# A change to a kernel

A Trainium2 kernel in raw Bass. Each change is traced through the code before it is run; then its result is given, and at the end why.

## The inputs

From the reference program:

~~~python
D_MODEL = 1024
BATCH = 1
SEQ = 512
DEPTH = 2
HEAD_DIM = 64
N_GROUP_HEADS = 4
GROUP_WIDTH = N_GROUP_HEADS * HEAD_DIM
MIX_WIDTH = 4 * GROUP_WIDTH
MLA_Q_RANK = 256
MLA_KV_RANK = 128
MLA_NOPE = 64
MLA_ROPE = 32
MLA_V = 64
SWA_KV_HEADS = 2
SWA_WINDOW = 128
IDX_HEADS = 8
IDX_DIM = 32
DSA_TOPK = 256
FOX_HEADS = 4
D_FF = 4 * D_MODEL
ROPE_THETA = 10000.0
Q_BLOCK = 128
EPS = 1e-6
IN_SPLITS = (
    MLA_Q_RANK, MLA_KV_RANK, MLA_ROPE,
    GROUP_WIDTH, SWA_KV_HEADS * HEAD_DIM, SWA_KV_HEADS * HEAD_DIM,
    GROUP_WIDTH, GROUP_WIDTH, GROUP_WIDTH, IDX_HEADS * IDX_DIM, IDX_DIM, IDX_HEADS,
    GROUP_WIDTH, GROUP_WIDTH, GROUP_WIDTH, FOX_HEADS,
)
IN_WIDTH = sum(IN_SPLITS)
DEPTH_2 = 1
DN_HEADS = 8
DN_DK = 128
DN_DV = 128
DN_QK_WIDTH = DN_HEADS * DN_DK
DN_WIDTH = DN_HEADS * DN_DV
CONV_K = 4
CHUNK = 64
DIL_CONFIGS = ((128, 1), (512, 4), (2048, 16))
HEADS_PER_GROUP = 4
ATTN_HEADS = HEADS_PER_GROUP * len(DIL_CONFIGS)
ATTN_HEAD_DIM = 64
def setup_inputs(seed=0):
    out = dict(first_inputs(seed))
    for name, value in second_inputs(seed + 1).items():
        if name != "x":
            out[name + "_2"] = value
    return out
def setup_inputs(seed=0):
    import zlib
    import numpy as np
    out = dict(_drawn_inputs(seed))
    spreads = {}
    factors = {'mla_q_norm': 8.0,
     'mla_kv_norm': 5.834,
     'swa_sinks': 8.0,
     'fox_b_f': 2.816,
     'norm_w_2': 6.739,
     'ada_b_2': 7.878,
     'a_log_2': 2.984,
     'dn_norm_w_2': 8.0,
     'final_norm_w_2': 2.79}
    for name, (base, spread) in spreads.items():
        noise = np.random.default_rng([zlib.crc32(name.encode()), seed]).standard_normal(out[name].shape)
        drawn = base * np.exp(spread * noise) if base else spread * noise
        out[name] = __import__('jax').numpy.asarray(drawn.astype(out[name].dtype))
    for name, factor in factors.items():
        out[name] = (out[name] * factor).astype(out[name].dtype)
    return out
~~~

## The kernel

This version passes the check below. Parts that the changes do not touch are left out, as marked.

~~~python
import itertools
from contextlib import ExitStack, contextmanager
import numpy as np
import concourse.bass as bass
from concourse import mybir
F32 = mybir.dt.float32
F32R = mybir.dt.float32r
BF16 = mybir.dt.bfloat16
ACT = mybir.ActivationFunctionType
ALU = mybir.AluOpType
AX_X = mybir.AxisListType.X
P = 128
S = 512
D = 1024
T = S // P
KD = D // P
DEPTH = 2
# ... lines 18 to 31 left out
VALUES_W = V_MLA + 256
def tok(name):
    return PLACE[name]
QA, KA, BQ, BK, CQ, CK, QI, KI, DQ, DK = 0, 4, 8, 10, 12, 14, 16, 18, 19, 21
# ... lines 36 to 40 left out
SPLIT_RING = 3
SLOT = 1056
PAIR_SLOT = 1088
class Chain:
    def __init__(self, eng, sem):
        self.eng, self.sem, self.n = eng, sem, 0
# ... lines 47 to 51 left out
    for _ in range(n):
        pe.matmul(bank[:, 0:P], ident_half[:], ident_half[:], start=True, stop=True)
class WeightRing:
    def __init__(self, nc, ctx):
        self.buf = ctx.enter_context(nc.sbuf_tensor("weight_ring", [P, RING, SLOT], F32))
        self.pairs = ctx.enter_context(nc.sbuf_tensor("weight_pairs", [P, SPLIT_RING, 2, PAIR_SLOT], F32R))
        self.landed = [ctx.enter_context(nc.semaphore(f"weights_landed_{i}")) for i in range(RING)]
        self.rounded = ctx.enter_context(nc.semaphore("weights_rounded"))
        self.split = ctx.enter_context(nc.semaphore("weights_split"))
# ... lines 61 to 109 left out
    def sems(self):
# ... lines 111 to 116 left out
def stage(nc, names):
    with ExitStack() as ctx:
        sems = [ctx.enter_context(nc.semaphore(n)) for n in names.split()]
        yield sems
        clear(nc, sems)
class Part:
    def __init__(self, nc, ctx):
        self.nc, self.ctx, self.block, self.made = nc, ctx, None, []
    def sems(self, prefix, names):
# ... lines 126 to 144 left out
def spread(ap, axis, n):
    ap = ap.unsqueeze(axis)
    shape = list(ap.shape)
    shape[axis] = n
    return ap.broadcast_to(shape)
Q_NORM, KV_NORM, PER_LAYER = 0, 2, 4
def opening(nc, sb, psum, weights, x, operand, small, a):
    ident = sb("ident", [P, P])
# ... lines 153 to 155 left out
    ident_half = sb("ident_half", [P, P], BF16)
# ... lines 157 to 159 left out
    sinks = sb("sinks", [P, DEPTH, 4])
# ... lines 161 to 167 left out
    with ExitStack() as ctx:
        early = ctx.enter_context(nc.sbuf_tensor("early_root", [P, 1], F32))
        window = ctx.enter_context(nc.sbuf_tensor("window", [P, 2 * P], F32))
# ... lines 171 to 174 left out
        with stage(nc, TAIL_SEMS + " filled cleared masked formed gains_landed vectors_landed others_landed "
                   "vectors_turned stored halved x_landed_0 x_landed_1 x_landed_2 x_landed_3") as sems, nc.Block() as block:
            filled, cleared, masked, formed, gains_landed, vectors_landed, others_landed, vectors_turned, stored, halved = sems[-14:-4]
# ... lines 178 to 246 left out
            def _(act):
                act.wait_ge(filled, 2)
                act.activation(early[:], eps[:], ACT.Sqrt)
                for t in range(T):
                    act.wait_ge(x_landed[t], 16)
                    norm.square(act, t)
                    norm.root(act, t)
                for t in range(T - 1):
                    norm.high(act, t)
                weights.high(act, 1 - SPLIT_RING)
                norm.high(act, T - 1)
                act.wait_ge(stored, 1)
                act.activation(silu_c[:], cols[:, 8:16], ACT.Silu)
            @block.tensor
            def _(pe):
                pe.wait_ge(masked, 1)
                pe.wait_ge(halved, 1)
                keep_busy(pe, psum[:, 7, :], ident_half, 40)
                for t in range(T):
                    norm.turn(pe, t)
                    if t < T - 1:
                        keep_busy(pe, psum[:, 7, :], ident_half, 12)
                pe.wait_ge(norm.low_rows, 2)
                pe.wait_ge(gains_landed, 16 * 2 * DEPTH)
                n = DEPTH * PER_LAYER
                pe.transpose(psum[:, 0, 0:n], gain_rows[:], ident[0:n, 0:n]).then_inc(vectors_turned, 1)
                pe.wait_ge(vectors_landed, 16 * 5)
                pe.transpose(psum[:, 1, 0:64], vec_rows[:], ident[0:64, 0:64])
                pe.transpose(psum[:, 1, 64:160], conv_rows[:], ident[0:96, 0:96]).then_inc(vectors_turned, 1)
                pe.wait_ge(norm.low_rows, 4)
                keep_busy(pe, psum[:, 2, :], ident_half, 60)
            @block.gpsimd
            def _(pool):
                own = Chain(pool, masked)
                pool.wait_ge(filled, 1)
                own(pool.affine_select(out=ident[:], in_=ident[:], compare_op=ALU.not_equal, fill=1.0, base=0,
                                       pattern=[[-1, P]], channel_multiplier=1))
                pool.wait_ge(filled, 4)
                own(pool.affine_select(out=causal[:], in_=causal[:], compare_op=ALU.is_ge, fill=MASKED, base=S - P,
                                       pattern=[[-1, S]], channel_multiplier=1))
                own(pool.affine_select(out=window[:], in_=window[:], compare_op=ALU.is_ge, fill=MASKED, base=P,
                                       pattern=[[-1, 2 * P]], channel_multiplier=1))
                own(pool.affine_select(out=window[:], in_=window[:], compare_op=ALU.is_gt, fill=MASKED, base=0,
                                       pattern=[[1, 2 * P]], channel_multiplier=-1))
    return ((ident, ones, causal, (ident_half, causal_half, window_half), gate_forms, eps),
            (gains, sinks, forget_bias), (cols, conv_cols, head_vecs, gate_row, silu_c))
TAIL_SEMS = ("gain_landed tile_done summed gated squared totalled rooted renormed squared_again rooted_again scaled turned "
             "high_rows low_rows tail_own")
class Norm:
    def __init__(self, psum, x, weights, ident, eps, small, work, operand, sems, again=None, ident_half=None):
        self.ident_half = ident_half
        self.SLOTS, self.TURNS = work.shape[1] - 1, 2
        self.psum, self.x, self.weights, self.ident, self.eps = psum, x, weights, ident, eps
        self.rows, self.gain, self.operand = work[:, 0:self.SLOTS, :], work[:, self.SLOTS, :], operand
        self.halves = [small[:, 0:4], small[:, 4:8]]
        self.total, self.root_of, self.rstd = small[:, 8:12], small[:, 12:16], small[:, 16:20]
# ... lines 303 to 399 left out
        psum, weights = self.psum, self.weights
# ... lines 401 to 407 left out
        psum, weights = self.psum, self.weights
# ... lines 409 to 438 left out
    def add(self, dve, c, t, end, gate=None):
# ... lines 440 to 494 left out
        if self.operand is not None:
            weights.high(act, end - SPLIT_RING + 1)
            self.high(act, T - 1)
class Job:
    def __init__(self, scores, width, mask, scale, values, sink=None, sinks=None):
# ... lines 500 to 516 stand in the diff
    def _(pe):
        def scores(p):
            pair = (2 * p, 2 * p + 1)
            if freed is not None and p < len(freed[1]):
                pe.wait_ge(freed[0], freed[1][p])
            for j in pair:
                if j >= SB:
                    pe.wait_ge(powered, j - SB + 1)
            for i in range(len(jobs[2 * p].scores)):
                for j in pair:
                    lhs, rhs = jobs[j].scores[i]
                    pe.matmul(psum[:, j % SB, 0:jobs[j].width], lhs, rhs, start=(i == 0), stop=False)
            for j in pair:
                first = jobs[j].width - jobs[j].mask.shape[1]
                pe.matmul(psum[:, j % SB, first:jobs[j].width], ident_half[:], jobs[j].mask, start=False,
# ... lines 532 to 538 stand in the diff
                    elif split_copies:
                        pe.wait_ge(copied_act, p)
                    else:
                        pe.wait_ge(copied_act, j - 1)
                for b in range(jobs[j].width // P):
                    mm = pe.transpose(psum[:, TB + j % 2, b * P:(b + 1) * P],
                                      probs[:, j % PB, b * P:(b + 1) * P], ident[:])
                mm.then_inc(turned, 1)
        def values(p):
# ... lines 548 to 578 stand in the diff
                    pe.wait_ge(sem, count_needed)
            if 0 <= p - VALUES < pairs:
                values(p - VALUES)
            if p == TURN:
                for sem, count_needed in turns_ready:
                    pe.wait_ge(sem, count_needed)
            if 0 <= p - TURN < pairs:
# ... lines 586 to 593 stand in the diff
        def largest(j):
            dve.wait_ge(scored, j + 1)
            dve.tensor_reduce(stats[:, 4, j:j + 1], psum[:, j % SB, 0:jobs[j].width], AX_X, ALU.max).then_inc(found, 1)
        def shift(j):
            job = jobs[j]
            dve.wait_ge(found, j + 1)
            if job.sink is None:
                dve.tensor_scalar(stats[:, 0, j:j + 1], stats[:, 4, j:j + 1], -job.scale, None,
                                  ALU.mult).then_inc(shifted, 1)
# ... lines 603 to 615 stand in the diff
            dve.wait_ge(turned, j + 1)
# ... lines 617 to 637 stand in the diff
            dve.tensor_tensor(low, psum[:, OUT + run % 2, :], high.bitcast(F32), ALU.subtract).then_inc(stored_low, 1)
        count, step, needed, picked = besides or (0, None, 0, None)
        n_besides = 0
        def beside(p, times):
            nonlocal n_besides
            for _ in range(times):
# ... lines 644 to 650 left out
        for p in range(pairs + STORE + 1):
            if count and p == needed:
                assert n_besides == count
                dve.wait_ge(besides_done, count)
            if p < pairs:
                largest(2 * p)
# ... lines 657 to 678 stand in the diff
            act.wait_ge(shifted, j + 1)
            if j >= PB:
                act.wait_ge(turned, j - PB + 1)
            act.activation(probs[:, j % PB, 0:job.width], psum[:, j % SB, 0:job.width], ACT.Exp,
                           bias=stats[:, 0, j:j + 1], scale=job.scale,
                           accum_out=stats[:, 1, j:j + 1]).then_inc(powered, 1)
        def copy(j):
            w = jobs[j].width
            act.wait_ge(turned, j + 1)
            if j >= 2:
# ... lines 689 to 695 stand in the diff
            if 0 <= p - TURN < pairs:
                copy(2 * (p - TURN))
                if not split_copies:
                    copy(2 * (p - TURN) + 1)
# ... lines 700 to 712 stand in the diff
        w = weights.take(pe)
        for kk in range(w[0].shape[1]):
            if written is not None:
                pe.wait_ge(written, k + 1)
            for t in range(T):
                tile = slice(t * P, (t + 1) * P)
# ... lines 719 to 723 left out
def product_by_channels(pe, psum, banks, weights, pair, chunks, written=None):
# ... lines 725 to 738 left out
def rows(w, k0, kk, c0, c1):
# ... lines 740 to 745 left out
class OutputProducts:
    def __init__(self, part, prefix, psum, x, weights, ident, ident_half, eps, small, work, lhs, per_half):
        self.per_half, self.weights, self.lhs, self.psum = per_half, weights, lhs, psum
        self.block = part.block
        self.tail = Residual(psum, x, weights, ident, eps, small, work, lhs, part.sems(prefix, TAIL_SEMS),
                             ident_half=ident_half)
        self.first = self.start = None
    def first_half(self, pe, stored_low, banks_freed):
        k, self.start = 0, self.weights.taken
        for i in range(self.per_half):
            w = self.weights.take(pe)
            for kk in range(w[0].shape[1]):
                if k == 0:
                    pe.wait_ge(*banks_freed)
                pe.wait_ge(stored_low, k + 1)
# ... lines 761 to 777 left out
        def _(sp):
            weights.send(sp, start + 1)
            sp.wait_ge(*rows_read)
            tail.load_gain(sp, gain_row)
            weights.send(sp, start + 2 * per_half - 1)
            tail.gain_loaded(sp)
        @self.block.tensor
        def _(pe):
            finish_woven(self.first)
            tail.second_half(pe, self.lhs, KD, per_half)
        @self.block.scalar
        def _(act):
            tail.finish_act(act, start, per_half)
        @self.block.vector
        def _(dve):
            tail.finish_dve(dve, start, per_half)
# ... lines 794 to 805 left out
def layers(nc, psum, x, operand, weights, consts, vectors, plans, small, besides_last, a):
    ident, ones, causal, (ident_half, causal_half, window), gate_forms, eps = consts
    all_gains, all_sinks, all_forget_bias = vectors
    table_rows = nc.inline_tensor(tables(), name="position_tables")
    for l, (_, n_out, n_down) in enumerate(plans):
        lay = ExitStack()
        def sb(name, shape, ctx=lay, dtype=F32):
            return ctx.enter_context(nc.sbuf_tensor(f"{name}_{l}", shape, dtype))
        gains = all_gains[:, l * PER_LAYER:(l + 1) * PER_LAYER]
        sinks = all_sinks[:, l, :]
        forget_bias = all_forget_bias[:, l:l + 1]
        last = l == DEPTH - 1
        with part(nc) as layer:
            with ExitStack() as mix:
                values = sb("values", [P, T, VALUES_W], mix)
# ... lines 821 to 827 left out
                with ExitStack() as ctx:
                    n_selected, held, scores_ready, turns_ready, values_ready, picked = front(
                        layer, f"front_{l}", psum, weights, operand, turned, values, sb("latents", [P, T, LATENT_W], ctx), gates,
                        chosen, gains, forget_bias[:, 0:1], gate_forms, small, ident, ident_half, causal,
                        sb("position_table", [P, TABLE_W], ctx)[:], table_rows,
                        sb("latent_t", [P, 3, 2, S], ctx, F32R)[:], sb("gate_work", [P, 3, S], ctx)[:], best, select)
                mixed = operand
                with ExitStack() as ctx:
                    jobs = layer_jobs(turned, values, gates, kept, causal_half, window, sinks)
                    n_jobs = len(jobs)
                    stores = [(mixed[:, c, 0, :], lambda bank: bank, mixed[:, c, 1, :]) for c in range(KD)]
                    sems = layer.sems(f"mix_{l}", ATTENTION_SEMS)
# ... lines 840 to 847 stand in the diff
                              output.fill(stored_low, (powered, n_jobs)))
                output.rest((scored, n_jobs // 4), a["norm2"][l:l + 1, :])
            besides = besides_last() if last else (None, None)
            with ExitStack() as ctx:
                hidden = sb("hidden", [P, KH, 2, S], ctx, F32R)
                work = sb("mlp_work", [P, 3, D], ctx)
                mlp(layer, f"mlp_{l}", (output.tail.low_rows, 2 * T), psum, x, weights, operand, hidden, KH, work, n_down // 2,
                    ident, ident_half, eps, small,
                    (a["final_norm"].rearrange("(o d) -> o d", o=1) if last else a["norm1"][l + 1:l + 2, :]), besides)
        lay.close()
class Modulation:
    LAG, SLOTS = 2, 3
# ... lines 860 to 874 left out
    def add(self, dve):
        i = self.n_added
        if i < self.count:
            k, part = i // 3, i % 3
            row, total = self.buf[:, i % self.SLOTS, :], self.sums[:, part, :]
# ... lines 880 to 888 left out
class UpProjection:
    B = 3
    def __init__(self, psum, weights, turned_x, hidden, n, work, start, sems, summed=None):
        self.summed = summed
        self.psum, self.weights, self.turned_x, self.hidden, self.n, self.start = psum, weights, turned_x, hidden, n, start
        flat = work[:].rearrange("p r d -> p (r d)").rearrange("p (b s) -> p b s", s=S)
        self.relu, self.square = flat[:, 0:self.B], flat[:, self.B:2 * self.B]
        self.rectified, self.squared, self.rounded, self.low = sems
# ... lines 897 to 937 left out
def mlp(part, prefix, input_ready, psum, x, weights, operand, hidden, n, work, per_half, ident, ident_half, eps, small, gain_row,
        besides=(None, None)):
# ... lines 940 to 947 left out
    sems, block = part.sems(prefix, names), part.block
# ... lines 949 to 954 left out
        _, masks = besides[0]
# ... lines 956 to 961 left out
    def _(sp):
        for f in range(n):
            weights.send(sp, start + f + 1)
            if f == 0:
                sp.wait_ge(*input_ready)
            if modulation is not None:
                modulation.send(sp)
        weights.send(sp, second)
        if modulation is not None:
            sp.dma_start(gate_row[:], gate_source.to_broadcast([P, D])).then_inc(biases_landed, 16)
        for f in range(n):
            weights.send(sp, second + f + 1)
            if modulation is not None:
                modulation.send(sp)
        weights.send(sp, down + per_half // 2)
        sp.wait_ge(low, n)
        tail.load_gain(sp, gain_row)
        if modulation is not None:
            sp.wait_ge(modulation.added, modulation.count)
            for i, row in enumerate(bias_rows):
                sp.dma_start(biases[:, i, :], row.to_broadcast([P, D])).then_inc(biases_landed, 16)
        weights.send(sp, end - 1)
        tail.gain_loaded(sp)
    if masks is not None:
        @block.gpsimd
        def _(pool):
            pool.wait_ge(*input_ready)
            masks(pool, Chain(pool, masked))
# ... lines 990 to 1020 left out
    def _(pe):
        pe.wait_ge(*input_ready)
        up_1.products(pe)
        for c in range(2):
            pe.wait_ge(rectified_1, n - 4 + 4 * c)
            product_by_tokens(pe, psum, 4 * c, weights, hidden, per_half, n, low_1)
        up.products(pe)
        tail.products(pe, down, hidden, n, per_half, low, ((rectified, n - 4), (rectified, n)), rows_between)
    @block.scalar
    def _(act):
        up_1.rectify(act)
        for i in range(first_down, second):
            weights.high(act, i)
        up.rectify(act)
        tail.finish_act(act, down, per_half)
    @block.vector
    def _(dve):
        up_1.squares(dve, modulation)
        for c in range(2):
            for i in range(per_half):
                weights.low(dve, first_down + c * per_half + i)
            dve.wait_ge(weights.items_done, first_down + (c + 1) * per_half)
            for t in range(T):
                cols = slice(c * 512, (c + 1) * 512)
                dve.tensor_tensor(x[:, t, cols], psum[:, 4 * c + t, :], x[:, t, cols], ALU.add).then_inc(summed_1, 1)
        up.squares(dve, modulation)
        dve.wait_ge(summed_1, 2 * T)
        tail.finish_dve(dve, down, per_half, None, between)
# ... lines 1049 to 1051 left out
SWAPPED = (BK, BQ, BQ + 1, CQ, CQ + 1, CK, CK + 1)
PAIR_TILES = ((KI, BK), (QI, QI + 1), (BQ, BQ + 1), (CQ, CQ + 1), (CK, CK + 1), (DQ, DQ + 1), (DK, DK + 1))
PAIR_COLS = (("ki", "ki", "ki", "ki", "bk"), ("qi",), ("bq",), ("cq_",), ("ck_",), ("dq",), ("dk",))
TOKEN_COLS = dict(A=("cv", "w"), B=("cq", "ckv", "kr", "f"), C=("bv", "dv"))
LATENT_W = 420
FRONT = ([("pair", 0), ("pair", 1)] + [("tokens", "A")] + [("pair", 2), ("pair", 3), ("pair", 4)] + [("tokens", "B")]
         + [("pair", 5), ("pair", 6), ("ukv", None), ("uq", None), ("tokens", "C")])
TABLE_W = 4 * S + P
def tables():
# ... lines 1061 to 1064 left out
    found = np.zeros((P, TABLE_W), np.float32)
# ... lines 1066 to 1094 left out
def front(part, prefix, psum, weights, operand, turned, values, lat, gates, chosen, gains, forget_bias, gate_forms, small, ident, ident_half, causal,
# ... lines 1096 to 1109 left out
    n_ring = len(SWAPPED)
# ... lines 1111 to 1125 left out
    sems, block, held = part.sems(prefix, names), part.block, {}
# ... lines 1127 to 1129 left out
     kr_permuted, kr_sined, q_permuted, q_sined, pool_own, copied_bk) = sems
# ... lines 1131 to 1164 left out
    def _(pe):
# ... lines 1166 to 1170 left out
        def dense():
            for kind, which, i, last, slot, d in steps():
# ... lines 1173 to 1181 left out
                elif kind == "tokens":
# ... lines 1183 to 1185 left out
                    per, width = w[0].shape[1], w[0].shape[2]
# ... lines 1187 to 1348 left out
    def _(dve):
        own = Chain(dve, dve_own)
# ... lines 1351 to 1392 left out
        def latent():
# ... lines 1394 to 1405 left out
            for k in range(3):
                dve.wait_ge(high, k + 1)
                dve.scalar_tensor_tensor(out=latent_t[:, k, 1, :], in0=psum[:, 4 + k, :], scalar=gains[:, k:k + 1],
                                         in1=latent_t[:, k, 0, :].bitcast(F32), op0=ALU.mult,
                                         op1=ALU.subtract).then_inc(low, 1)
# ... lines 1411 to 1432 left out
        def turn_q():
            for s in range(2):
                for hh in range(2):
                    h = 2 * s + hh
                    dve.wait_ge(q_permuted, h + 1)
                    dve.wait_ge(roped_pool, n_ring + 1 + (1 if h == 3 else 0))
                    dve.tensor_tensor(q_tmp(h), psum[64:96, 2 * ((9 + s) % 2) + hh, :], sin_32[64:96],
                                      ALU.mult).then_inc(q_sined, 1)
# ... lines 1441 to 1444 left out
    def _(pool):
        own = Chain(pool, pool_own)
        own(pool.memset(turned[0:64, KA, :], 0.0))
        pool.wait_ge(table_landed, 16)
        for r, tile in enumerate(SWAPPED):
# ... lines 1450 to 1453 left out
            if tile == BK:
                own(pool.tensor_tensor(turned[64:128, BK + 1, :], x[64:128], other[64:128], ALU.add))
                pool.tensor_tensor(x[0:64], x[0:64], other[0:64], ALU.add).then_inc(roped_pool, 1)
            else:
                pool.tensor_tensor(x, x, other, ALU.add).then_inc(roped_pool, 1)
        pool.wait_ge(tokens_stored, 2 * T)
        pool.wait_ge(squared, 2 * T)
        pool.tensor_copy(spread_f.rearrange("p t (h c) -> p t h c", h=4),
                         spread(lat[:, :, LATENT_W - 4:LATENT_W], 3, 32)).then_inc(repeated, 1)
        pool.wait_ge(kr_permuted, 1)
        pool.wait_ge(kr_sined, 1)
        own(pool.tensor_tensor(keys_rope(0), keys_rope(0), cos_32[64:96], ALU.mult))
        for h in (1, 2, 3):
            own(pool.tensor_tensor(keys_rope(h), keys_rope(0), q_tmp(KR_TMP), ALU.add))
        pool.tensor_tensor(keys_rope(0), keys_rope(0), q_tmp(KR_TMP), ALU.add).then_inc(roped_pool, 1)
        for h in range(4):
            pool.wait_ge(q_permuted, h + 1)
# ... lines 1471 to 1478 stand in the diff
    per_tile = 2 * TOP_K // 8 + 1
    def step(dve, i):
        t, i = 1 + i // per_tile, i % per_tile
        s = chosen[:, t - 1, 0:(t + 1) * P]
        if i == per_tile - 1:
            return dve.tensor_scalar(kept[:, t - 1, 0:(t + 1) * P], s, TAKEN / 2, MASKED, ALU.is_gt, ALU.mult)
# ... lines 1485 to 1488 left out
def layer_jobs(turned, values, gates, chosen, causal, window, sinks):
    jobs = []
    for group in JOB_ORDER:
        for pair in range(2):
# ... lines 1493 to 1536 left out
GROUPS = 3
# ... lines 1538 to 1563 left out
    before, sums_of_taps, squares, soft, sigmoids, scratch = work
# ... lines 1565 to 1586 left out
        def _(sp):
            sp.dma_start(x_kept[:], x[:]).then_inc(x_stored, 16)
            weights.send(sp, end)
            sp.wait_ge(x_stored, 16)
# ... lines 1591 to 1774 left out
        def _(pool):
            pool.wait_ge(x_stored, 16)
            for c in range(2 * H):
                if c < H:
                    pool.wait_ge(evicted, c + 1)
                    src = tokens(k_tok, c)
                else:
                    pool.wait_ge(activated, c + 1)
                    src = by_token(tiles[c])
                if c >= H + NSQ:
                    pool.wait_ge(turned, c - NSQ + 1)
                elif c >= NSQ:
                    pool.wait_ge(reduced, c - NSQ + 1)
                pool.tensor_tensor(by_token(squares[c % NSQ]), src, src, ALU.mult).then_inc(squared, 1)
def woven(order, held=None, **programs):
# ... lines 1790 to 1796 left out
    for _ in program:
# ... lines 1798 to 1813 left out
def delta(nc, psum, weights, turned_x, spilled, staging, q_t, k_t, k_tok, v_tok, decay_rows, beta_t, tok_cols, last_decay,
# ... lines 1815 to 1822 left out
    READ, OUT, ADDED, DENSE, SLOTS = 3, 4, 5, 6, 3
    start = weights.taken
    pairs = n_dense // 2
# ... lines 1826 to 2225 left out
def row_gate_products(part, psum, weights, pair, pair_ready, merged, gate_ready, bank_free):
    start = weights.taken
    end = start + KD
    times_done, = part.sems("rows", "times_done")
    block = part.block
    @block.sync
    def _(sp):
        weights.send(sp, end)
    @block.tensor
    def _(pe):
        pe.wait_ge(*pair_ready)
        for c in range(0, KD, 2):
            pe.wait_ge(*bank_free[c // 2])
            product_by_channels(pe, psum, ((c + 4) % 8, (c + 5) % 8), weights, pair, KD)
    @block.scalar
    def _(act):
        for c in range(KD):
            weights.high(act, start + c + 1)
    @block.vector
    def _(dve):
        for c in range(KD):
            weights.low(dve, start + c + 1)
            dve.wait_ge(weights.items_done, start + 2 * (c // 2) + 2)
            dve.wait_ge(gate_ready, c + 1)
            dve.tensor_tensor(merged[:, c, :], psum[:, (c + 4) % 8, :], merged[:, c, :], ALU.mult).then_inc(times_done, 1)
# ... lines 2251 to 2259 left out
def second_items(w_in, w_proj_a, w_proj_b, w_out):
    one = lambda w: w.rearrange("o r c -> (o r) c")
    win, wa, wb, wout = (one(w) for w in (w_in, w_proj_a, w_proj_b, w_out))
    KB = wb.shape[0] // P
# ... lines 2264 to 2271 left out
def second_part(nc, psum, x, turned_x, weights, consts, vectors, masks, plan, small, out, a):
    ident, ones, causal, (ident_half, causal_half, window), gate_forms, eps = consts
    cols, conv_cols, head_vecs, gate_row, silu_c = vectors
    decay_mask, level_masks, window_incl_half, residues_half = masks
    _, n_conv, n_out, KB = plan
    n_conv += weights.taken
    with ExitStack() as all2:
        def sb(name, shape, ctx=all2, dtype=F32):
            return ctx.enter_context(nc.sbuf_tensor(name, shape, dtype))
# ... lines 2281 to 2299 left out
                                    (sb("before", [P, 3, S + 3], c2), sb("tap_sums", [P, 2, S], c2), [b[:, i, :] for b in (sb("squares", [P, 2, S], c2),
                                      x[:, 3, :].rearrange("p (i s) -> p i s", i=2)) for i in range(2)],
                                     sb("soft", [H, 2, S], c2), sb("sigmoids", [2 * H, S], c2)[:],
                                     (x[0:H, 0, :].rearrange("p (a s) -> p a s", a=2), x[0:H, 2, 0:4 * T], x[0:H, 1, 0:S],
                                      x[0:H, 1, S:2 * S])), n_conv, (x, x_kept))
# ... lines 2305 to 2317 left out
        with ExitStack() as ctx:
            y_pair = sb("y_pair", [P, KD, 2, S], ctx, F32R)
            q = sb("q_dilated", [P, KB, S], ctx)
            stats = sb("stats_2", [P, 5, 2 * GROUPS * 2 * T], ctx)
            y = x[:].rearrange("p t d -> p (t d)").rearrange("p (c s) -> p c s", s=S)[:, 0:KB, :]
            k = k_t[:, 0:KB, :]
            v = q_t.rearrange("p c s -> p (c s)")[:, 0:T * KB * P].rearrange("p (t c) -> p t c", t=T)
            with part(nc) as merge:
                stored, v_stored, low, gate_ready = projected_and_gated(
                    merge, psum, weights, turned_x, v_tok, q_t, y_pair, merged, k_t.rearrange("p c s -> p (c s)"), spilled, cols,
                    ident, sb("o_stats", [P, 4, T * H], ctx), y, q, k, v, KB)
# ... lines 2329 to 2335 stand in the diff
                        merge, scores_done, powers_done, psum, weights, turned_x, q_t, k, spilled[2 * H:2 * H + KB], y, y_pair,
                        stats, sb("lse", [4, GROUPS, S], c2), sb("top", [4, 2, S], c2), sb("pair", [4, 2, P], c2), ident, KB)
                merged_and_last_products(
                    merge, gate_stored, banks_weighed, y_low, z_weighted, psum, weights, y_pair, KB, q_t, merged, turned_x, x,
                    x_kept, ident, eps, small, qk[:].rearrange("p n s -> p (n s)")[:, D:6 * D].rearrange("p (r d) -> p r d", d=D),
                    n_out // 2, a["final_norm_w_2"].rearrange("(o d) -> o d", o=1), gate_row, qk[:, 0:2, :], out)
PROJECT_ORDER = ("dense dense gated dense gated dense gated dense gated dense gated dense gated dense gated dense gated dense gated "
                 "dense gated dense dense dense dense dense gated dense dense dense").split()
def projected_and_gated(part, psum, weights, operand, o_tok, z, y_pair, gate_a, junk, spilled, cols, ident, o_stats, v_t, q, k, v, C):
    base = weights.taken
    pairs = 3 * C // 2
    N_STATS = T * H
    order = PROJECT_ORDER
    found = [(dst[:, c, :], c // 2) for dst in (v_t, q, k) for c in range(C)]
    def by_head(ap):
        return ap.rearrange("p (h c) -> p h c", h=H)
    (z_landed, gate_landed, stored, o_squared, o_mean, o_root, o_own, o_scaled, z_ready, turned, gated, high, low, v_turned,
     v_stored, gate_ready) = part.sems("heads", "z_landed gate_landed stored o_squared o_mean o_root o_own o_scaled z_ready "
                                       "turned gated high low v_turned v_stored gate_ready")
    block = part.block
    @block.sync
    def _(sp):
        sp.dma_start(z, spilled[0:H].rearrange("c p s -> p c s")).then_inc(z_landed, 16)
        def dense():
            for d in range(2 * pairs):
                weights.send(sp, base + d + 1)
                if d == 12:
                    sp.wait_ge(turned, H)
                    sp.dma_start(gate_a, spilled[H:2 * H].rearrange("c p s -> p c s")).then_inc(gate_landed, 16)
                yield
        woven(order, dense=dense())
    @block.tensor
    def _(pe):
        def dense():
            for p in range(pairs):
                if p >= 2:
                    pe.wait_ge(stored, 2 * (p - 1))
# ... lines 2373 to 2409 left out
    def _(act):
# ... lines 2411 to 2423 left out
        def gated_steps():
# ... lines 2425 to 2445 left out
            for c in range(C):
# ... lines 2447 to 2449 left out
                act.activation(v[:, :, c * P:(c + 1) * P], psum[:, 4 + c % 4, :].rearrange("p (t c) -> p t c", t=T),
                               ACT.Copy).then_inc(v_stored, 1)
# ... lines 2452 to 2458 left out
    def _(dve):
        own = Chain(dve, o_own)
# ... lines 2461 to 2464 left out
        def gated_steps():
# ... lines 2466 to 2472 left out
            for t in range(T):
                o = by_head(o_tok[:, t, :])
                dve.tensor_tensor(o, o, spread(o_stats[:, 3, t * H:(t + 1) * H], 2, P), ALU.mult).then_inc(o_scaled, 1)
            yield
            for half in range(2):
# ... lines 2478 to 2483 left out
                for h in range(4 * half, 4 * half + 4):
                    dve.wait_ge(high, h + 1)
                    dve.tensor_tensor(y_pair[:, h, 1, :], z[:, h, :], y_pair[:, h, 0, :].bitcast(F32),
                                      ALU.subtract).then_inc(low, 1)
# ... lines 2488 to 2490 left out
def dilated_attention(part, ready, freed, psum, q, k, v, y, stats, C, window_incl, causal, residues, ident, ident_half, sb):
    jobs = []
    for g in range(GROUPS):
        for pair in range(2):
            for b, i in itertools.product(range(T), (2 * pair, 2 * pair + 1)):
# ... lines 2496 to 2499 left out
                keys = slice(blocks[0] * P, (b + 1) * P)
                mask = (window_incl[:, 2 * P - w:2 * P], causal[:], residues[:])[g]
                jobs.append(Job([(q[r:r + 64, c, b * P:(b + 1) * P], k[r:r + 64, c, keys])], w, mask, 64 ** -0.5,
                                [v[:, kb, c * P + r:c * P + r + 64] for kb in blocks]))
    stores = [(permuted(y[:, c, :], c // 2), lambda bank, g=c // 2: in_order(bank, g), None)
# ... lines 2505 to 2512 stand in the diff
def gate_and_merge_weights(part, scores_done, powers_done, psum, weights, operand, gate_b, z, spilled_z, y, y_pair, stats, lse, top, pair, ident, C):
    base = weights.taken
    order = GATE_ORDER
    (z_landed, stored, logged, z_ready, weighted, turned, dve_own, summed_lse, powered, spread_done, weighed, high,
     low) = part.sems("merge", "z_landed stored logged z_ready weighted turned dve_own summed_lse powered spread_done "
                      "weighed high low")
    block = part.block
    @block.sync
    def _(sp):
        sp.wait_ge(*scores_done)
        sp.dma_start(z, spilled_z.rearrange("c p s -> p c s")).then_inc(z_landed, 16)
        weights.send(sp, base + KD)
        sp.wait_ge(z_landed, 16)
    @block.tensor
    def _(pe):
        def dense():
            for p in range(KD // 2):
                if p == 0:
                    pe.wait_ge(*powers_done)
                if p >= 2:
                    pe.wait_ge(stored, 2 * (p - 1))
# ... lines 2534 to 2542 left out
        def merge():
# ... lines 2544 to 2571 left out
    def _(act):
# ... lines 2573 to 2582 left out
        def merge():
# ... lines 2584 to 2601 left out
    def _(dve):
        own = Chain(dve, dve_own)
# ... lines 2604 to 2607 left out
        def merge():
# ... lines 2609 to 2649 left out
    def _(pool):
        for c in range(C):
            pool.wait_ge(z_ready, c + 1)
            pool.tensor_tensor(y[:, c, :], y[:, c, :], z[:, c, :], ALU.mult).then_inc(weighted, 1)
    return stored, weighed, low, weighted
def merged_and_last_products(part, gate_stored, banks_weighed, y_low, z_weighted, psum, weights, y_pair, C, gate_b, merged, operand, x, x_kept, ident, eps, small, work, per_half,
# ... lines 2656 to 2658 left out
    sems = part.sems("last", TAIL_SEMS + " x_landed gate_taken merged_done high low out_landed")
    block = part.block
# ... lines 2661 to 2663 left out
    def _(sp):
        weights.send(sp, start + 1)
        sp.wait_ge(y_low, C)
        sp.dma_start(x[:], x_kept[:]).then_inc(x_landed, 16)
        weights.send(sp, last)
        sp.wait_ge(z_weighted, C)
        tail.load_gain(sp, gain_row)
        weights.send(sp, last + 2 * per_half)
        for t in range(T):
            sp.wait_ge(tail.scaled, t + 1)
            sp.dma_start(out[0, t * P:(t + 1) * P, :], tail.rows[:, t % T, :]).then_inc(out_landed, 16)
        sp.wait_ge(out_landed, 16 * T)
    @block.tensor
    def _(pe):
        for c in range(0, KD, 2):
            if c < 4:
                pe.wait_ge(gate_stored, 6 + c)
            else:
                pe.wait_ge(banks_weighed, C)
            product_by_channels(pe, psum, (c, c + 1), weights, y_pair, C, y_low if c == 0 else None)
        tail.products(pe, last, operand, KD, per_half, low, ((gate_taken, T), (gate_taken, KD)))
    @block.scalar
    def _(act):
        def round_merged(c):
            act.wait_ge(merged_done, c + 1)
            act.activation(operand[:, c, 0, :], merged[:, c, :], ACT.Copy).then_inc(high, 1)
        for c in range(KD):
            weights.high(act, start + c)
            if c >= 2:
                round_merged(c - 2)
        round_merged(KD - 2)
        round_merged(KD - 1)
        tail.finish_act(act, last, per_half)
    @block.vector
    def _(dve):
        def rest(c):
            dve.wait_ge(high, c + 1)
            dve.tensor_tensor(operand[:, c, 1, :], merged[:, c, :], operand[:, c, 0, :].bitcast(F32),
                              ALU.subtract).then_inc(low, 1)
        for c in range(KD):
            weights.low(dve, start + c)
            dve.wait_ge(weights.items_done, start + 2 * (c // 2) + 2)
            dve.tensor_tensor(gate_b[:, c, :], psum[:, c, :], gate_b[:, c, :], ALU.mult).then_inc(gate_taken, 1)
            dve.wait_ge(gate_taken, c + 1)
            dve.tensor_tensor(merged[:, c, :], merged[:, c, :], gate_b[:, c, :], ALU.add).then_inc(merged_done, 1)
            if c:
                rest(c - 1)
        rest(KD - 1)
        dve.wait_ge(low, KD)
        dve.wait_ge(x_landed, 16)
        tail.finish_dve(dve, last, per_half, (gate_row, products))
def program(nc, a, out):
    with ExitStack() as ctx:
        def sb(name, shape, dtype=F32, ctx=ctx):
            return ctx.enter_context(nc.sbuf_tensor(name, shape, dtype))
        psum = ctx.enter_context(nc.psum_tensor("psum", [P, 8, 512], F32))
# ... lines 2720 to 2760 left out
~~~

## The check

Each version is built for the chip and then run in the instruction-level simulator with its race detector on. The run must end, and the outputs must be finite and agree with the reference within bounds. A version can fail by a data race, a semaphore race, a deadlock, NaN or inf, wrong values, a read of memory that it has not written, or a refusal by the build. The simulator fills memory that was never written with NaN and refuses most reads of bytes that still belong to an earlier tile.

## Change 1, to the kernel above

~~~diff
--- before.py
+++ after.py
@@ -500,17 +500,17 @@
         self.scores, self.width, self.mask, self.scale = scores, width, mask, scale
         self.values, self.sink, self.sinks = values, sink, sinks
 RUN = 8
-TURN, VALUES, SINKS, FINISH, FLIP, STORE = 2, 3, 4, 7, 8, 9
-def attention(block, psum, jobs, stores, ident, ident_half, probs, probs_t, o_rows, stats, sems, besides=None, ready=(),
+HOLD, TURN, VALUES, STORE = 1, 3, 4, 8
+def attention(block, psum, jobs, stores, ident, ident_half, probs, probs_t, stats, sems, besides=None, ready={},
               freed=None, turns_ready=(), values_ready=(), held=None, fill=None):
-    (scored, found, shifted, powered, turned, copied_act, copied_dve, valued, normed, flipped, stored, stored_low,
+    (scored, found, shifted, powered, inverted, normed, turned, copied_act, copied_dve, valued, stored, stored_low,
      dve_own, besides_done, sink_shifted, sink_powered) = sems
     in_pairs = stores[0][2] is not None
     split_copies = besides is None
     n, pairs, runs = len(jobs), len(jobs) // 2, len(jobs) // RUN
     SB, PB = 4, probs.shape[1]
     TB, OUT = 4, 6
-    with_sinks = [r for r in range(runs) if jobs[RUN * r].sinks is not None]
+    with_sinks = [p for p in range(pairs) if jobs[2 * p].sinks is not None]
     def at_run(p, lag):
         return (p - lag) // 4 if p >= lag and (p - lag) % 4 == 0 and (p - lag) // 4 < runs else None
     @block.tensor
@@ -532,7 +532,7 @@
                           stop=True).then_inc(scored, 1)
         def turn(p):
             for j in (2 * p, 2 * p + 1):
-                pe.wait_ge(powered, j + 1)
+                pe.wait_ge(normed, j + 1)
                 if p:
                     if split_copies and j % 2:
                         pe.wait_ge(copied_dve, p)
@@ -548,31 +548,26 @@
             run = 2 * p // RUN
             if run >= 2 and 2 * p % RUN == 0:
                 pe.wait_ge(stored_low if in_pairs else stored, run - 1)
-            for j in (2 * p, 2 * p + 1):
-                if split_copies and j % 2:
-                    pe.wait_ge(copied_dve, p + 1)
-                elif split_copies:
-                    pe.wait_ge(copied_act, p + 1)
-                else:
-                    pe.wait_ge(copied_act, j + 1)
-                col = 64 * (j % RUN)
-                nb = len(jobs[j].values)
-                for b, v in enumerate(jobs[j].values):
-                    mm = pe.matmul(psum[:, OUT + run % 2, col:col + 64], probs_t[:, j % 2, b * P:(b + 1) * P], v,
-                                   start=(b == 0), stop=(b == nb - 1))
-                mm.then_inc(valued, 1)
-        def flip(run):
-            pe.wait_ge(normed, run + 1)
-            for t in range(T):
-                mm = pe.transpose(psum[:, OUT + run % 2, t * P:(t + 1) * P], o_rows[:, run % 2, t * P:(t + 1) * P],
-                                  ident[:])
-            mm.then_inc(flipped, 1)
-        for sem, count_needed in ready:
-            pe.wait_ge(sem, count_needed)
+            pair = (2 * p, 2 * p + 1)
+            if split_copies:
+                pe.wait_ge(copied_act, p + 1)
+                pe.wait_ge(copied_dve, p + 1)
+            else:
+                pe.wait_ge(copied_act, 2 * p + 2)
+            tile = slice(P * (p % T), P * (p % T + 1))
+            nb = len(jobs[2 * p].values)
+            for b in range(nb):
+                for h, j in enumerate(pair):
+                    mm = pe.matmul(psum[64 * h:64 * h + 64, OUT + run % 2, tile], jobs[j].values[b],
+                                   probs_t[:, j % 2, b * P:(b + 1) * P], start=(b == 0), stop=(b == nb - 1))
+                    if b == nb - 1:
+                        mm.then_inc(valued, 1)
         for p in range(pairs + STORE + 1):
+            for sem, count_needed in ready.get(p, ()):
+                pe.wait_ge(sem, count_needed)
             if p < pairs:
                 scores(p)
-            if p == TURN - 1 and held is not None:
+            if p == HOLD and held is not None:
                 finish_woven(held["pe"])
             if p == VALUES:
                 for sem, count_needed in values_ready:
@@ -586,8 +581,6 @@
                 turn(p - TURN)
             if fill is not None and p in (pairs + TURN - 1, pairs + VALUES - 1):
                 fill(pe)
-            if at_run(p, FLIP) is not None:
-                flip(at_run(p, FLIP))
     @block.vector
     def _(dve):
         own = Chain(dve, dve_own)
@@ -603,13 +596,10 @@
             else:
                 dve.scalar_tensor_tensor(out=stats[:, 0, j:j + 1], in0=stats[:, 4, j:j + 1], scalar=-job.scale,
                                          in1=job.sink, op0=ALU.mult, op1=ALU.min).then_inc(shifted, 1)
-        def shift_sinks(run):
-            js = slice(RUN * run, RUN * (run + 1))
-            def by_pair(ap):
-                return ap.rearrange("p (t h) -> p t h", h=2)
-            dve.wait_ge(shifted, RUN * (run + 1))
-            dve.tensor_tensor(by_pair(stats[:, 3, js]), by_pair(stats[:, 0, js]), spread(jobs[RUN * run].sinks, 1, T),
-                              ALU.subtract).then_inc(sink_shifted, 1)
+        def shift_sinks(p):
+            js = slice(2 * p, 2 * p + 2)
+            dve.wait_ge(shifted, 2 * p + 2)
+            dve.tensor_tensor(stats[:, 3, js], stats[:, 0, js], jobs[2 * p].sinks, ALU.subtract).then_inc(sink_shifted, 1)
         def copy(p):
             j = 2 * p + 1
             w = jobs[j].width
@@ -617,21 +607,15 @@
             if p:
                 dve.wait_ge(valued, j - 1)
             dve.tensor_copy(probs_t[:, 1, 0:w], psum[:, TB + 1, 0:w]).then_inc(copied_dve, 1)
-        def finish(run):
-            js = slice(RUN * run, RUN * (run + 1))
-            dve.wait_ge(valued, RUN * (run + 1))
+        def invert(p):
+            js = slice(2 * p, 2 * p + 2)
+            dve.wait_ge(powered, 2 * p + 2)
             total = stats[:, 1, js]
-            if run in with_sinks:
-                dve.wait_ge(sink_powered, with_sinks.index(run) + 1)
+            if p in with_sinks:
+                dve.wait_ge(sink_powered, with_sinks.index(p) + 1)
                 own(dve.tensor_tensor(stats[:, 4, js], total, stats[:, 3, js], ALU.add))
                 total = stats[:, 4, js]
-            own(dve.reciprocal(stats[:, 2, js], total))
-            if run >= 2:
-                dve.wait_ge(flipped, run - 1)
-            def by_job(ap):
-                return ap.rearrange("p (j c) -> p j c", j=RUN)
-            dve.tensor_tensor(by_job(o_rows[:, run % 2, :]), by_job(psum[:, OUT + run % 2, :]),
-                              spread(stats[:, 2, js], 2, 64), ALU.mult).then_inc(normed, 1)
+            dve.reciprocal(stats[:, 2, js], total).then_inc(inverted, 1)
         def store_low(run):
             dve.wait_ge(stored, run + 1)
             high, _, low = stores[run]
@@ -657,22 +641,22 @@
                 largest(2 * p + 1)
                 shift(2 * p)
                 shift(2 * p + 1)
+                if p in with_sinks:
+                    shift_sinks(p)
                 beside(p, 6)
-            if p == TURN - 1 and held is not None:
+            if 0 <= p - 1 < pairs:
+                invert(p - 1)
+            if p == HOLD and held is not None:
                 finish_woven(held["dve"])
-            if at_run(p, SINKS) in with_sinks:
-                shift_sinks(at_run(p, SINKS))
             if split_copies and 0 <= p - TURN < pairs:
                 copy(p - TURN)
-            if at_run(p, FINISH) is not None:
-                finish(at_run(p, FINISH))
             if in_pairs and at_run(p, STORE) is not None:
                 store_low(at_run(p, STORE))
     @block.scalar
     def _(act):
-        def power_sinks(run):
-            js = slice(RUN * run, RUN * (run + 1))
-            act.wait_ge(sink_shifted, with_sinks.index(run) + 1)
+        def power_sinks(p):
+            js = slice(2 * p, 2 * p + 2)
+            act.wait_ge(sink_shifted, with_sinks.index(p) + 1)
             act.activation(stats[:, 3, js], stats[:, 3, js], ACT.Exp).then_inc(sink_powered, 1)
         def power(j):
             job = jobs[j]
@@ -689,7 +673,7 @@
                 act.wait_ge(valued, j - 1)
             act.activation(probs_t[:, j % 2, 0:w], psum[:, TB + j % 2, 0:w], ACT.Copy).then_inc(copied_act, 1)
         def store(run):
-            act.wait_ge(flipped, run + 1)
+            act.wait_ge(valued, RUN * (run + 1))
             out, bank_view, _ = stores[run]
             act.activation(out, bank_view(psum[:, OUT + run % 2, :]), ACT.Copy).then_inc(stored, 1)
         for p in range(pairs + STORE + 1):
@@ -700,13 +684,19 @@
             if p < pairs:
                 power(2 * p)
                 power(2 * p + 1)
-            if p == TURN - 1 and held is not None:
+                if p in with_sinks:
+                    power_sinks(p)
+            if p == HOLD and held is not None:
                 finish_woven(held["act"])
-            if at_run(p, SINKS) in with_sinks:
-                power_sinks(at_run(p, SINKS))
             if at_run(p, STORE) is not None:
                 store(at_run(p, STORE))
-ATTENTION_SEMS = ("scored found shifted powered turned copied_act copied_dve valued normed flipped stored stored_low "
+    @block.gpsimd
+    def _(pool):
+        for j in range(n):
+            pool.wait_ge(inverted, j // 2 + 1)
+            rows = probs[:, j % PB, 0:jobs[j].width]
+            pool.tensor_scalar(rows, rows, stats[:, 2, j:j + 1], None, ALU.mult).then_inc(normed, 1)
+ATTENTION_SEMS = ("scored found shifted powered inverted normed turned copied_act copied_dve valued stored stored_low "
                   "dve_own besides_done sink_shifted sink_powered")
 def product_by_tokens(pe, psum, bank, weights, lhs, n_items, chunks, written=None, k=0):
     for i in range(n_items):
@@ -840,8 +830,9 @@
                     scored, powered, stored_low = sems[0], sems[3], sems[11]
                     output = OutputProducts(layer, f"out_{l}", psum, x, weights, ident, ident_half, eps, small,
                                             flat_turned[:, 0:3 * D].rearrange("p (r d) -> p r d", d=D), operand, n_out // 2)
-                    attention(layer.block, psum, jobs, stores, ident, ident_half, sb("probs", [P, 6, S], ctx),
-                              sb("probs_t", [P, 2, S], ctx), sb("o_rows", [P, 2, S], ctx),
+                    probs_t = sb("probs_t", [P, 2, S], ctx)
+                    sb("kept_free", [P, T * LATENT_W + TABLE_W - 2 * S], ctx)
+                    attention(layer.block, psum, jobs, stores, ident, ident_half, sb("probs", [P, 8, S], ctx), probs_t,
                               sb("stats", [P, 5, n_jobs], ctx), sems,
                               (select[0] - n_selected, lambda dve, i: select[1](dve, n_selected + i), 3 * n_jobs // 8, picked),
                               scores_ready, None, turns_ready, values_ready, held,
@@ -1471,8 +1462,8 @@
             own(pool.tensor_tensor(query_rope(h), query_rope(h), cos_32[64:96], ALU.mult))
             pool.wait_ge(q_sined, h + 1)
             pool.tensor_tensor(query_rope(h), query_rope(h), q_tmp(h), ALU.add).then_inc(roped_pool, 1)
-    scores_ready = ((raw_stored, 2 * len(PAIR_TILES) + 8), (q_sined, 4), (roped_pool, n_ring + 1 + 4), (copied_bk, 32))
-    turns_ready = ((tokens_stored, 2 * T + T // 2),)
+    scores_ready = {0: ((raw_stored, 2 * len(PAIR_TILES) + 8), (q_sined, 4), (roped_pool, n_ring + 1 + 2), (copied_bk, 32))}
+    turns_ready = ((roped_pool, n_ring + 1 + 4), (tokens_stored, 2 * T + T // 2))
     values_ready = ((stored_dve, T - T // 2), (values_stored, 2))
     return n_selected, held, scores_ready, turns_ready, values_ready, (selected, n_selected)
 def select_keys(chosen, kept, best):
@@ -2329,7 +2320,7 @@
                 times_done = row_gate_products(merge, psum, weights, y_pair, (low, H), merged, gate_ready,
                                                ((v_stored, KB), (v_stored, KB), (stored, 3 * KB), (stored, 3 * KB)))
                 scores_done, powers_done = dilated_attention(
-                    merge, ((stored, 3 * KB), (v_stored, KB)), (times_done, (KD - 2, KD)), psum, q, k, v, y, stats, KB,
+                    merge, {0: ((stored, 3 * KB), (v_stored, KB))}, (times_done, (KD - 2, KD)), psum, q, k, v, y, stats, KB,
                     window_incl_half, causal_half, residues_half, ident, ident_half, sb)
                 with ExitStack() as c2:
                     gate_stored, banks_weighed, y_low, z_weighted = gate_and_merge_weights(
@@ -2505,8 +2496,8 @@
               for c in range(C)]
     sems = part.sems("dilated", ATTENTION_SEMS)
     with ExitStack() as c2:
-        attention(part.block, psum, jobs, stores, ident, ident_half, sb("probs2", [P, 6, 2 * P], c2),
-                  sb("probs_t2", [P, 2, 2 * P], c2), sb("o_rows2", [P, 2, S], c2), stats, sems, None, ready, freed)
+        attention(part.block, psum, jobs, stores, ident, ident_half, sb("probs2", [P, 8, 2 * P], c2),
+                  sb("probs_t2", [P, 2, 2 * P], c2), stats, sems, None, ready, freed)
     scored, powered = sems[0], sems[3]
     return (scored, len(jobs)), (powered, len(jobs))
 GATE_ORDER = "dense merge dense merge dense merge dense merge dense merge dense merge dense merge dense".split()
~~~

### Trace

1. Hunks in order.
- Constants: HOLD, TURN, VALUES, STORE = 1, 3, 4, 8; `o_rows` goes; new semaphore `inverted`, `flipped` goes; `with_sinks` counts pairs.
- `turn`: waits `normed` instead of `powered`.
- `values`: operands swapped, output `psum[64 * h:64 * h + 64, OUT + run % 2, tile]`; `flip` removed; `ready` keyed by p.
- The flip call is removed from the PE loop.
- `shift_sinks(p)`: per pair, `stats[:, 3, js]`.
- `invert(p)` replaces `finish`: `stats[:, 2]`, `stats[:, 4]`, `inverted`.
- DVE loop: `shift_sinks(p)`, `invert(p - 1)`.
- `power_sinks(p)` per pair; `store` waits `valued`.
- New GpSimd block scales `probs` in place, increments `normed`; semaphore names reordered.
- `layers`: `probs` 8 slots, `probs_t` first, `kept_free` padding.
- `front`: the `roped_pool` count before scores falls from n_ring+5 to n_ring+3; the full count moves to `turns_ready`.
- Dilated attention: dict `ready`, `probs2` 8 slots, no `o_rows2`.

2. Names and indices. The list has 16 names, as does the unpacking. Positions 0, 3 and 11 are still `scored`, `powered`, `stored_low`, so `sems[0], sems[3], sems[11]` keep their meaning.

3. Normalisation chain. Can `turn` read unscaled rows? `power(j)` writes `probs[:, j % PB]` and `stats[:, 1, j]`, then raises `powered`. `invert(p)` waits `powered >= 2p+2`. Pool waits `inverted >= j // 2 + 1`: j=0,1 need 1, j=9 needs 5, the last needs `pairs`. `turn` waits `normed >= j + 1`. Slot reuse with PB=8: `power(8)` waits `turned >= 1`, which follows `normed >= 1`. The operands are SBUF only, legal for GpSimd, and `stats[:, 2, j]` is written by `reciprocal` before `inverted` rises. Consecutive Pool instructions touch different slots, each core on its own partitions. Closed by `pe.wait_ge(normed, j + 1)`.

4. Sinks. `shift_sinks(p)` waits `shifted >= 2p+2`; `power_sinks` waits `sink_shifted`; `invert` waits `sink_powered`. `stats[:, 4, js]` is overwritten only after `powered`, which follows `shifted`, the last reader. The old `spread(sinks, 1, T)` over `(t h)` with h=2 implies `sinks` is [P, 2], matching `js`. The removed `finish` used `own(...)` in the same way between add and reciprocal; the body of its call is left out.

5. Deadlock? PE order at trip p: scores(p), values(p−4), turn(p−3). ACT order: copy of pair p−3, power pair p, store. DVE order: largest/shift pair p, invert(p−1), copy(p−3). Trip 5: scores(5) needs `powered >= 8` for j=11, given in ACT trip 3. values(1) needs `copied_act` from ACT trip 4, which needs turn(1) of PE trip 4 and `valued` of pair 0, also PE trip 4. turn(2) needs invert(2), DVE trip 3. `power(11)` needs `turned >= 4`, from turn(1). Last trips: `pairs + STORE + 1` covers values(pairs−1) at pairs+3 and the last store at 4(runs−1)+8 = pairs+4. Every wait points to an earlier trip or an earlier place in the same trip. Whether the `held` work at p=1 needs Pool lies in left-out lines; the new Pool code is appended after the front's.

6. `probs_t` reuse. `copy(j)` waits `valued >= j - 1`. For j=2 that is 1, j=0's last matmul; slot 0 is read only by h=0 matmuls, and that is the last of them. For j=3 it is 2, the end of the pair. The Trainium skill, "TensorE: Matmul & The Clock Gate", states that matmuls complete in program order, so one increment on the last suffices.

7. PSUM groups in `values`. h=0 writes partitions 0–63, h=1 writes 64–127, both with `start=(b == 0)` in one bank. The Trainium skill, "PSUM — Partial Sum Buffer", gives the zero region as bank × quadrants written and calls groups in different quadrants independent; its warning concerns different row tiles, and both use all 128 rows. A later pair's start clears bits only of finished groups. Shapes: lhsT [128, 64], rhs [128, 128], out [64, 128]. Layout: head h at rows 64h, token tile `p % T`, which equals the old flip of columns 128t + 64h. Both jobs of a pair share b, hence `nb`.

8. Output banks. `store(0)` at p=8 waits `valued >= 8`, reached by values(3) at PE trip 7. values(4) writes bank 7 while ACT reads bank 6. values(8) waits `stored_low` (or `stored`) >= 1 before rewriting bank 6. `store_low` waits `stored`, so DVE and ACT never share the bank. No conflict.

9. Weakened `roped_pool`. Counts: n_ring=7 from `SWAPPED`, 8 after the keys, 9..12 after query heads 0..3. The new wait is 10: heads 0 and 1. Could a score read head 2 or 3 early? Jobs run group, pair of heads, token tile. If MLA is first, pairs 0–3 use heads 0,1 and pair 4 starts heads 2,3. The wait for 12 sits at `p == TURN` = 3, before scores(4). Any later position is covered too. `JOB_ORDER` and the job body are left out; the loop `for pair in range(2)` supports this order.

10. SBUF aliasing. Pool still reads `q_tmp`, `cos_32` while early attention work starts. The front allocates latents (1680 floats), the table (2176), `latent_t` (3072), `gate_work` (1536). Attention allocates `probs_t` (1024) plus `kept_free` (1680+2176−1024), so `probs` begins exactly at 3856, on `latent_t`, spans 4096 floats and reaches 1024 into `gate_work`; `stats` follows. Table and latents are thus spared by early writes. `probs_t` is first written after turn(0), behind `turns_ready`, which holds the full 12 and `tokens_stored`. `probs` slots 0–5 lie on `latent_t`; slots 6,7 lie on `gate_work` and are written at trip 3, after the `held` work issued at trip 1; `stats` lies in the third row of `gate_work` from trip 0. Where `q_tmp` lives and who last reads `gate_work` are left out. Before the change `probs` covered latents and table, so the padding removes an overlap that the weaker wait would have exposed.

11. Space. Attention scope grows from 5120 to 7952 floats plus `stats`; the front's scope at the same base was 8464 floats, so the peak holds unless `stats` exceeds 512 floats (5 × 64 = 320 for 64 jobs). The dilated buffers total 2560 floats against 3072 before.

12. Removed waits. `flipped` and the old `normed` guarded only `o_rows` and the output bank, now guarded in step 8. `scored, n_jobs // 4` guards the gain load into `turned` and is unchanged. After the dilated attention, `pe.wait_ge(*powers_done)` frees score banks; PE program order covers its own transposes. Buffers opened later in `c2` may overlay `probs2`; their writers are left out.

13. Weighing. No printed line leaves a certain fault. The riskiest new access is scores reading query heads 2,3 while Pool still rotates them, closed by `(roped_pool, n_ring + 1 + 4)` in `turns_ready` at p=3. Next comes `stats` and `probs` over `gate_work`, a possible race resting on unseen lines, then a builder refusal of the partition-64 matmul output. The version is expected to pass.

Verdict before the run: it passes the check (chance of passing: 66 in 100).

### Result

The version failed with a data race.

~~~text
RaceCondition: Serialization hazard (Pool instruction with Q7 core 0 reading SBUF partitions 64-79 then Pool instruction with Q7 core 4 reading SBUF partitions 64-79): the earlier instruction is Pool instruction #47 and engine Pool is only synchronized with Pool instructions through #46 when the current instruction issues; two Q7 cores both reading, or both writing, the same 16 SBUF partitions at the same time can corrupt data and hang the Pool engine (seen on trn2 hardware). Make the Pool engine wait for the earlier instruction's completion before it issues the current one.
Earlier instruction:
I-1969 :  PL TensorTensor wait:S[front_0_q_sined]>=4 out=[dt.float32@turned_qk_0_set+755200:[[11776, 32], [1, 512]]] in=[dt.float32@turned_qk_0_set+755200:[[11776, 32], [1, 512]], dt.float32@latents_0_set+107520:[[1680, 32], [1, 512]]] op=AluOpType.add  update:S[front_0_roped_pool]++1
Current instruction:
I-3552 :  PL TensorScalarPtr wait:S[mix_0_inverted]>=1 out=[dt.float32@probs_0_set:[[4096, 128], [1, 128]]] in=[dt.float32@probs_0_set:[[4096, 128], [1, 128]], dt.float32@stats_0_set+128:[[320, 128], [1, 1]]] op0=AluOpType.mult reverse0=False op1=AluOpType.bypass reverse1=False apply_transpose=False is_tensor_scalar_addr=False is_scalar_tensor_tensor=False is_tensor_tensor_scan=False negate_second_output=False  update:S[mix_0_normed]++1
~~~

## Trying a fix

The message pairs two Pool instructions. I-1969, Pool instruction #47, is the last rotation in `front`, `query_rope(h)` plus `q_tmp(h)` for h=3. Its operands start at partition 64, so Q7 core 0 reads 64-79. I-3552 is the new scaling of `probs`. It starts at partition 0, so core 4 reads 64-79. It waits only for `inverted` >= 1. That count follows the scores of pair 0, which wait for `roped_pool` at `n_ring + 1 + 2` = 10, whereas #47 raises it to 12. Pool is therefore known complete only through #46. Step 9 follows that weakened count to PE alone. The new gpsimd block sets the fault off: appending it after the front's work orders issue, not cores. Pool must wait for its own count of 12 before scaling. The end of the front's Pool program supplies this once and keeps the early scores. The dilated scaling follows no printed Pool instruction at another start within its part.

~~~diff
--- before.py
+++ after.py
@@ -1463,4 +1463,5 @@
             pool.wait_ge(q_sined, h + 1)
             pool.tensor_tensor(query_rope(h), query_rope(h), q_tmp(h), ALU.add).then_inc(roped_pool, 1)
+        pool.wait_ge(roped_pool, n_ring + 1 + 4)
     scores_ready = {0: ((raw_stored, 2 * len(PAIR_TILES) + 8), (q_sined, 4), (roped_pool, n_ring + 1 + 2), (copied_bk, 32))}
     turns_ready = ((roped_pool, n_ring + 1 + 4), (tokens_stored, 2 * T + T // 2))
~~~

The count is 7 + 1 + 4 = 12, and every printed increment of `roped_pool` comes from Pool before this wait, so it needs nothing later and cannot add a deadlock. Every scaling then issues after #47 completes, and all scalings start at partition 0, so each core keeps its own partitions. No space changes. The remaining risk is a fault the first one hid: `stats` and `probs` over `gate_work`, or the output at partition 64, which rest partly on left-out lines. Chance of passing: 74 in 100.

The patched version passed the check.

The run confirms that the wait for 12 at the end of the front's Pool code cures the fault; the patched version was not run on a chip. It gives up only overlap between the last rotation and the first scaling; the early scores stay.

"Pool is therefore known complete only through #46" misderives the number: a count of 10 reaches only head 1's addition. #46 is head 3's `own(...)` multiplication, completed likely through `Chain`, whose call is left out.

## Why change 1 failed

The deciding rule comes from the message: two Q7 cores must not read the same 16 partitions at once, although the tensors differ. The Trainium skill, "GPSIMD Engine Reference", agrees that consecutive Pool instructions are no barrier. The passing kernel had no Pool block in `attention` and waited for 12 before any score. On trn2 such an overlap has been seen to corrupt data and hang the engine, as the message says; whether the cores meet depends on timing.

The trace in hindsight. Step 3 closed the Pool block with "Consecutive Pool instructions touch different slots, each core on its own partitions". That holds among the new instructions, which all start at partition 0, but it does not close the block against the front's earlier Pool code: the cores are counted from the operand's start partition.

Step 5 noted that "the new Pool code is appended after the front's" but tested it only for deadlock. Step 9 counted 10 and 12 correctly, yet asked only whether PE reads heads 2 and 3 early.

No step paired the first `pool.tensor_scalar` with the instruction before it. The printed `cos_32[64:96]` shows a 32-partition operand starting at 64, and the last add lacks `own(...)`. Step 13 therefore ranked the wrong access as the riskiest and left this pair out of its risks.

The message bears out the 320 floats for `stats` in step 11, and it places `q_tmp(3)` in `latents`, which step 10 left open. The overlap with `gate_work` named in step 13 was not reported, and the patched version passes with that allocation unchanged.

To carry over. When a change appends GpSimd instructions behind earlier GpSimd code, or lowers a wait on a Pool-raised semaphore, compare the start partitions of the operands. Where different cores could both read, or both write, the same 16 partitions, as with 64:96 against 0:128, the later instruction must issue after the earlier one has completed, even if the tensors differ. The same wait is needed where it reads bytes that another core wrote.
